# A change to a kernel

A Trainium2 kernel in raw Bass. Each change is traced through the code before it is run; then its result is given, and at the end why.

## The inputs

From the reference program:

~~~python
D_MODEL = 1024
BATCH = 1
SEQ = 128
DEPTH = 4
DEC_BATCH = 1
DEC_SEQ = 256
PAST_LEN = 128
GRID_W = 64
N_MIXERS = 4
Q_BLOCK = 128
RMS_EPS = 1e-6
ROPE_THETA = 10000.0
NEG_INF = -1e30
D_FF = 2816
FFN_RES = 0.5
N_MOD = 9
HEAD_DIM = 64
A_HEADS = 16
A_KV_HEADS = 4
A_WINDOW = 128
B_HEADS = 16
B_KV_HEADS = 4
C_HEADS = 16
C_Q_RANK = 384
C_KV_RANK = 256
C_NOPE = 64
C_ROPE = 32
C_V = 64
C_QK = C_NOPE + C_ROPE
D_HEADS = 16
NA_ROWS = 8
NA_COLS = 16
NA_QCOLS = 16
NA_KCOLS = 2 * NA_COLS
N_A = (DEPTH + 3) // 4
N_B = (DEPTH + 2) // 4
N_C = (DEPTH + 1) // 4
N_D = DEPTH // 4
kernel_name = 'hybrid_diffusion_interleaved_step'
~~~

The reference program's inputs, by name, type and shape:

~~~text
x_prompt: float32 [1, 128, 1024]
x_sample: float32 [1, 256, 1024]
cache_a_k: float32 [1, 1, 128, 4, 64]
cache_a_v: float32 [1, 1, 128, 4, 64]
cache_b_k: float32 [1, 1, 128, 4, 64]
cache_b_v: float32 [1, 1, 128, 4, 64]
cache_c_kv: float32 [1, 1, 128, 256]
cache_c_krope: float32 [1, 1, 128, 32]
cache_d_k: float32 [1, 1, 128, 16, 64]
cache_d_v: float32 [1, 1, 128, 16, 64]
c: float32 [1, 1024]
c_ctx: float32 [1024]
mod_w: float32 [4, 1024, 9216]
mod_b: float32 [4, 9216]
norm_ff1: float32 [4, 1024]
norm_mix: float32 [4, 1024]
norm_ff2: float32 [4, 1024]
ff1_w_gu: float32 [4, 1024, 5632]
ff1_w_down: float32 [4, 2816, 1024]
ff2_w_gu: float32 [4, 1024, 5632]
ff2_w_down: float32 [4, 2816, 1024]
a_w_qkv: float32 [1, 1024, 1536]
a_q_norm: float32 [1, 64]
a_k_norm: float32 [1, 64]
a_sink: float32 [1, 16]
a_w_o: float32 [1, 1024, 1024]
b_w_qkv: float32 [1, 1024, 1536]
b_q_norm: float32 [1, 64]
b_k_norm: float32 [1, 64]
b_w_o: float32 [1, 1024, 1024]
c_w_down: float32 [1, 1024, 672]
c_q_lnorm: float32 [1, 384]
c_kv_lnorm: float32 [1, 256]
c_w_uq: float32 [1, 384, 1536]
c_w_ukv: float32 [1, 256, 2048]
c_q_norm: float32 [1, 96]
c_k_norm: float32 [1, 96]
c_w_o: float32 [1, 1024, 1024]
d_w_qkv: float32 [1, 1024, 3072]
d_q_norm: float32 [1, 64]
d_k_norm: float32 [1, 64]
d_rpb: float32 [1, 16, 15, 31]
d_w_o: float32 [1, 1024, 1024]
~~~

## The kernel

This version passes the check below. Parts that the changes do not touch are left out, as marked.

~~~python
from contextlib import ExitStack
import numpy as np
import concourse.bass as bass
from concourse import mybir
ALU = mybir.AluOpType
ACT = mybir.ActivationFunctionType
AX = mybir.AxisListType
F32 = mybir.dt.float32
F32R = mybir.dt.float32r
P = 128
D = 1024
KD = D // P
N_CTX = 128
N_LAT = 256
N_TOK = N_CTX + N_LAT
TT = N_TOK // P
N_MOVE = N_TOK + 2
N_PAST = 128
D_FF = 2816
KF = D_FF // P
DEPTH = 4
N_STAGE = 3 * DEPTH
HD = 64
HEADS = 16
KV_HEADS = 4
GRID_W = 64
GRID_H = N_LAT // GRID_W
A_WINDOW = 128
C_Q_RANK, C_KV_RANK, C_ROPE, C_NOPE = 384, 256, 32, 64
KQ, KC = C_Q_RANK // P, C_KV_RANK // P
C_QK = C_NOPE + C_ROPE
C_DOWN = C_Q_RANK + C_KV_RANK + C_ROPE
NA_ROWS, NA_COLS = 8, 16
RPB_R, RPB_C = 2 * NA_ROWS - 1, 2 * NA_COLS - 1
RPB_PAD = GRID_W - NA_COLS
RPB_W = RPB_C + 2 * RPB_PAD
RMS_EPS = 1e-6
# ... lines 38 to 43 left out
DN_CHUNK = KF * P
WO_STEPS = KD // 2
# ... lines 46 to 53 stand in the diff
SLOT = QKV_CHUNK
N_PART = 9
SLAB_SLOTS = 3
BOOT_PARTS = 2
# ... lines 58 to 62 left out
LATE_SLABS = 3
B_NORM = 7
B_DN = (4, 5)
B_S = (0, 2)
B_PT = (4, 5)
# ... lines 68 to 72 left out
GROUPS = {"A": 4, "B": 4, "C": 8, "D": 8}
HPG = {"A": 4, "B": 4, "C": 2, "D": 2}
KVPG = {"A": 1, "B": 1, "C": 2, "D": 2}
def stage_kind(s):
    return "ABCD"[(s // 3) % 4] if s % 3 == 1 else "F"
# ... lines 78 to 85 left out
CB = chunk_base()
def slab_plan():
    plan, n, rows = {}, BOOT_PARTS * KD + LATE_SLABS, KD * N_PART * DEPTH
# ... lines 89 to 102 left out
def proj_tiles(kind):
    return 4 if kind == "C" else TT
def proj_bank(g, t):
    return (t, B_P - t, B_P)[min(g, 2)]
# ... lines 107 to 135 left out
class Count:
    def __init__(self, sem, start=0):
        self.sem, self.n, self.at = sem, start, {}
    def mark(self, key, times=1):
        self.at[key] = self.n
        self.n += times
    def after(self, key, i=0):
        return self.at[key] + i + 1
class Chain:
    def __init__(self, eng, s):
        self.eng, self.sem, self.base, self.per, self.i, self.local = eng, s, 0, 0, None, 0
# ... lines 147 to 149 left out
    def link(self, ins):
        ins.then_inc(self.sem, 1)
        self.local += 1
        self.eng.wait_ge(self.sem, self.value())
# ... lines 154 to 159 left out
    if kind in "AB":
# ... lines 161 to 164 left out
def build(nc, a, out):
    with ExitStack() as ctx:
        def sb(name, shape, dt=F32):
            return ctx.enter_context(nc.sbuf_tensor(name, shape, dt))[:]
        def sem(name):
            return ctx.enter_context(nc.semaphore(name))
        ps = ctx.enter_context(nc.psum_tensor("ps", [P, 8, 512], F32))[:]
        x = sb("x", [P, KD, N_TOK])
        h_hi = sb("h_hi", [P, KD, N_MOVE], F32R)
        h_lo = sb("h_lo", [P, KD, N_MOVE], F32R)
        w_raw = [sb(f"w_raw{i}", [P, SLOT]) for i in range(2)]
        w_hi = [sb(f"w_hi{i}", [P, SLOT], F32R) for i in range(2)]
        w_lo = [sb(f"w_lo{i}", [P, SLOT], F32R) for i in range(2)]
        ident = sb("ident", [P, P])
# ... lines 179 to 198 left out
        w_split_hi = Count(sem("w_split_hi"))
        w_split_lo = Count(sem("w_split_lo"), 2)
        w_used = Count(sem("w_used"), 2)
# ... lines 202 to 210 left out
        x_updated = Count(sem("x_updated"), 2)
# ... lines 212 to 226 left out
        h_ready = Count(sem("h_ready"))
        proj_made = Count(sem("proj_made"))
        raw_ready = Count(sem("raw_ready"))
        rsq_ready = Count(sem("rsq_ready"))
        hms_ready = Count(sem("hms_ready"))
        hrs_ready = Count(sem("hrs_ready"))
# ... lines 233 to 242 left out
        o_made = Count(sem("o_made"))
        ot_hi_ready = Count(sem("ot_hi_ready"))
# ... lines 245 to 250 stand in the diff
        c_hi_ready = sem("c_hi_ready")
        c_t_ready = sem("c_t_ready")
        bias_in = [sem("bias_in0"), sem("bias_in1")]
        out_done = sem("out_done")
        kv_out = sem("kv_out")
        pe_step, act_step, dve_step, pool_step = (sem(n) for n in ("pe_step", "act_step", "dve_step", "pool_step"))
# ... lines 257 to 259 left out
        for s in range(N_STAGE):
# ... lines 261 to 265 left out
            if kind == "F":
                for c in (act_ready, a_ready, u_ready, silu_ready, act_hi_ready, prod_ready):
                    c.mark(s, GU_STEPS)
                rbc_ready.mark(s)
# ... lines 270 to 278 stand in the diff
                    rsq_ready.mark((s, g))
                    hms_ready.mark((s, g))
                    hrs_ready.mark((s, g))
# ... lines 282 to 306 left out
        tiles = {}
        for kind in "FABCD":
            with ExitStack() as own:
# ... lines 310 to 328 left out
                if kind == "C":
# ... lines 330 to 334 left out
                    cdn = v["cdn"].rearrange("p t c -> p (t c)")
                    v["sqq"] = cdn[:, 0:6 * C_QK].rearrange("p (t h c) -> p t h c", t=TT, h=2)
                    v["sqk"] = cdn[:, 6 * C_QK:6 * C_QK + 8 * C_NOPE].rearrange("p (t h c) -> p t h c", t=4, h=2)
                    early = v["p"][2].rearrange("p h c -> p (h c)")
# ... lines 339 to 344 stand in the diff
                    v["cqT_lo"] = part("cqT_lo", [P, KQ, N_TOK], F32R)
                    v["ckT_hi"] = part("ckT_hi", [P, KC, N_TOK + N_PAST], F32R)
                    v["ckT_lo"] = part("ckT_lo", [P, KC, N_TOK + N_PAST], F32R)
# ... lines 348 to 395 left out
        slab, junk = tiles["F"]["slab"], tiles["F"]["junk"]
# ... lines 397 to 405 left out
        for kind in "ABCD":
# ... lines 407 to 410 left out
        n_down = {"A": 0, "B": 0, "C": 2, "D": 0}
# ... lines 412 to 418 left out
        def width(s, c):
            if c == CB[s + 1] - CB[s]:
                return width(s + 1, 0) if s + 1 < N_STAGE else 0
            if stage_kind(s) == "F":
                return GU_CHUNK if c < GU_STEPS else DN_CHUNK
            return chunk_src(s, c)[1]
# ... lines 425 to 430 left out
        def _(sp):
# ... lines 432 to 455 left out
            for s in range(N_STAGE):
                f = 2 * (s // 3) + (s % 3 == 2)
                if stage_kind(s) == "F":
                    for c in range(GU_STEPS + DN_STEPS):
# ... lines 460 to 465 left out
                        if c == 1 and s % 3 == 2:
                            sp.wait_ge(x_updated.sem, x_updated.after(s - 1, KD - 1))
                            sp.wait_ge(kv_out, kv_sent[s])
# ... lines 469 to 475 left out
                else:
                    for c in range(CB[s + 1] - CB[s]):
                        src, n = chunk_src(s, c)
                        load_w(CB[s] + c - c % 2, c % 2, n, src)
                        if c == 0:
# ... lines 481 to 489 stand in the diff
            pool.memset(neghalf[:], -0.5).then_inc(pool_step, 1)
            pool.wait_ge(pool_step, 2)
            def power(dst, src, ready, key, done):
                pool.wait_ge(ready.sem, ready.after(key))
                n = src.shape[1]
                pool.tensor_tensor(dst, src, neghalf[:, 0:n], ALU.pow).then_inc(done.sem, 1)
            for s in range(N_STAGE):
# ... lines 497 to 501 left out
                pool.wait_ge(w_used.sem, w_used.at[s])
# ... lines 503 to 506 left out
                def load_bias(g):
                    if g >= 2:
                        pool.wait_ge(max_ready.sem, max_ready.after((s, g - 2, 1)))
                    for rl in range(2):
                        for h in range(2):
                            src = a["d_rpb"]
                            at = ((2 * g + h) * RPB_R + 5 - rl) * RPB_W
# ... lines 514 to 516 left out
                                           ).then_inc(bias_in[g % 2], 16)
                if kind == "D":
# ... lines 519 to 534 stand in the diff
                        kw = KVPG[kind] * HD
                        pool.wait_ge(qn_ready.sem, qn_ready.after((s, g)))
                        key = v["kout"][:] if kind == "D" else v["qn"][:, 0, HPG[kind] * HD:HPG[kind] * HD + kw]
                        pool.dma_start(out[f"new_{kind.lower()}_k"][:, g * kw:(g + 1) * kw], key).then_inc(kv_out, 16)
                        pool.dma_start(out[f"new_{kind.lower()}_v"][:, g * kw:(g + 1) * kw],
                                       v["raw"][g % 4][:, 0, QKV_W - kw:QKV_W]).then_inc(kv_out, 16)
            pool.wait_ge(kv_out, kv_sent[N_STAGE - 1])
        @block.tensor
        def _(pe):
            chain = Chain(pe, pe_step)
            pe.sem_inc(w_used.sem, 2)
# ... lines 546 to 589 left out
            def dn_step(s, m, par, first=False):
                c = GU_STEPS + m
                pe.wait_ge(w_split_hi.sem, w_split_hi.after(s, c))
                pe.wait_ge(x_updated.sem, x_updated.at[s] + m - 1)
                if first:
                    pe.wait_ge(act_ready.sem, act_ready.after(s, KF - 3))
                for k in range(KF):
                    if first and k >= KF - 2:
                        pe.wait_ge(act_ready.sem, act_ready.after(s, k))
                    for y in (act_hi, act_lo):
                        pe.matmul(ps[:, B_DN[par], 0:N_TOK], w_hi[par][:, k * P:(k + 1) * P],
                                  y[:, k * N_TOK:(k + 1) * N_TOK], start=(k == 0 and y is act_hi), stop=False)
                pe.wait_ge(w_split_lo.sem, w_split_lo.after(s, c))
                for k in range(KF):
# ... lines 604 to 634 stand in the diff
                if t == 0 and k0 == 0:
                    pe.wait_ge(w_split_hi.sem, w_split_hi.after(s, c))
                    pe.wait_ge(w_split_lo.sem, w_split_lo.after(s, c))
                if g >= 2 and k0 == 0:
                    n = raw_ready.at[(s, g)] + t
                    pe.wait_ge(raw_ready.sem, n)
                project(s, g, t, range(k0, k1))
            def first_projection(s):
                kind = stage_kind(s)
# ... lines 644 to 652 stand in the diff
                kind = stage_kind(s)
                v = tiles[kind]
                g = p // per_pair(kind)
                pe.wait_ge(qn_ready.sem, qn_ready.after((s, g)))
                if p == 0:
                    pe.wait_ge(raw_ready.sem, raw_ready.after((s, 1), proj_tiles(kind) - 1))
                if p >= 2:
                    pe.wait_ge(pt_ready.sem, pt_ready.after((s, p - 2, 1), 1))
                for i, (what, n, w) in enumerate(qkt_types(kind, p)):
                    bank = B_PT[i % 2]
                    if i >= 2:
                        pe.wait_ge(qkt_ready.sem, qkt_ready.after((s, p), i - 2))
                    if kind == "C":
                        col = n + (2 if what == "k" else 0)
# ... lines 667 to 733 left out
                def turned(i, col):
                    return v["pt"][2 * (b % 2) + i][:, col:col + P]
# ... lines 736 to 761 left out
            def compress(s):
                v = tiles["C"]
                for c in range(2):
                    w = C_DOWN_COLS[c]
                    pe.wait_ge(w_split_hi.sem, w_split_hi.after(s, c))
                    pe.wait_ge(w_split_lo.sem, w_split_lo.after(s, c))
                    if c == 0:
                        for k in range(KD):
                            pe.wait_ge(h_ready.sem, h_ready.after(s, k))
                            for t in range(TT):
                                for i, (lh, rh) in enumerate(((h_hi, w_hi), (h_hi, w_lo), (h_lo, w_hi))):
                                    mm = pe.matmul(ps[:, C_BANKS[0][t], 0:w], lh[:, k, t * P:(t + 1) * P],
                                                   rh[0][:, k * w:(k + 1) * w],
                                                   start=(k == 0 and i == 0), stop=(k == KD - 1 and i == 2))
# ... lines 776 to 793 stand in the diff
                for c in range(2):
                    for k in range(KD):
# ... lines 796 to 807 left out
                rows = ident.rearrange("p (n c) -> p n c", n=4)[:, :, 0:2]
# ... lines 809 to 815 left out
            for s in range(N_STAGE):
# ... lines 817 to 835 left out
                            dn_step(s, i + par, par)
                    continue
# ... lines 838 to 846 stand in the diff
                    first, last = ahead(kind, b)
                    if b < BATCHES:
# ... lines 849 to 880 left out
        def _(act):
            chain = Chain(act, act_step)
            def split_hi(n, par, w):
                act.wait_ge(w_landed[par], landed(n))
                act.wait_ge(w_used.sem, n + par + 1)
                act.activation(w_hi[par][:, 0:w], w_raw[par][:, 0:w], ACT.Copy).then_inc(w_split_hi.sem, 1)
# ... lines 887 to 907 left out
            def square(s, m, par):
                act.wait_ge(x_updated.sem, x_updated.after(s, m))
                act.activation(sq[par][:, 0:N_TOK], x[:, m, :], ACT.Square).then_inc(sq_ready.sem, 1)
                if s % 3:
                    if s + 1 < N_STAGE:
                        next_hi(s + 1, m)
# ... lines 914 to 930 left out
            def raw(s, g, t):
# ... lines 932 to 934 left out
                if last:
                    act.wait_ge(w_used.sem, w_used.after(s, n_down[kind] + g))
                else:
                    act.wait_ge(proj_made.sem, proj_made.after((s, g), t))
                if t == 0 and g >= 4 and kind != "C":
                    act.wait_ge(kv_out, kv_sent[s, g - 4])
                bank = ps[:, proj_bank(g, t), :]
                if kind != "C":
# ... lines 943 to 950 stand in the diff
                kind = stage_kind(s)
                v = tiles[kind]
                act.wait_ge(raw_ready.sem, raw_ready.after((s, g), proj_tiles(kind) - 1))
                if kind != "C":
                    if g >= 1:
                        done = hms_ready if kind == "D" else qn_ready
                        act.wait_ge(done.sem, done.after((s, g - 1)))
                    nn = (HPG[kind] + KVPG[kind]) * HD
                    act.activation(v["nrm"][:], v["raw"][g % 4][:, :, 0:nn], ACT.Square).then_inc(rsq_ready.sem, 1)
                    return
                if g == 0:
# ... lines 962 to 968 stand in the diff
                v = tiles[kind]
                for i, (what, n, w) in enumerate(qkt_types(kind, p)):
                    act.wait_ge(qkt_made.sem, qkt_made.after((s, p), i))
                    dst = v["kt" if what == "k" else "qt"][0:w, n, :]
                    src = ps[0:w, B_PT[i % 2], 0:dst.shape[1]]
                    if kind in "AB":
                        act.activation(dst, src, ACT.Copy).then_inc(qkt_ready.sem, 1)
                    else:
                        j = 0 if what == "q" else 1
                        act.activation(dst, src, ACT.Copy, scale=v["gT"][0:w, j:j + 1]).then_inc(qkt_ready.sem, 1)
# ... lines 979 to 989 left out
            def latent_probabilities(s, b):
# ... lines 991 to 999 left out
                if kind == "A":
                    act.wait_ge(sink_shifted.sem, sink_shifted.after((s, p, x)))
                    ins = act.activation(st[:, 3, 0:n], st[:, 3, 0:n], ACT.Exp)
                ins.then_inc(exp_ready.sem, 1)
            def p_copy(s, b):
# ... lines 1005 to 1007 left out
                if b >= 2:
                    act.wait_ge(o_made.sem, o_made.at[(s, p, x)] - 1)
                for i in range(2):
                    act.wait_ge(pt_made.sem, pt_made.after((s, p, x), i))
                    act.activation(tiles[kind]["pt"][2 * (b % 2) + i][:, 0:w], ps[:, B_PT[i], 0:w],
                                   ACT.Copy).then_inc(pt_ready.sem, 1)
            def o_hi(s, p):
                act.wait_ge(o_made.sem, o_made.after((s, p, 1)))
                act.activation(turned_out(stage_kind(s), p)[0], ps[:, B_O, 0:N_TOK],
# ... lines 1017 to 1040 stand in the diff
                        act.wait_ge(ssq_ready.sem, ssq_ready.after(-1, m - 2))
                    act.activation(sq[m % 2][:, 0:N_TOK], x[:, m, :], ACT.Square).then_inc(sq_ready.sem, 1)
# ... lines 1043 to 1045 left out
            for c in range(2):
                act.activation(cond[:, c, :].rearrange("p (b c) -> p b c", b=2), ps[:, 2 * c:2 * c + 2, :],
                               ACT.Copy).then_inc(cond_ready, 1)
# ... lines 1049 to 1052 left out
            act.activation(boot_rows, ps[:, B_BOOT[0], 0:BOOT_W], ACT.Copy).then_inc(boot_rows_ready, 1)
            for m in range(KD):
                next_hi(0, m)
            for s in range(N_STAGE):
# ... lines 1057 to 1076 left out
                n_g, nd = GROUPS[kind], n_down[kind]
                last = proj_tiles(kind) - 1
                def split_chunk(c):
                    if width(s, c):
# ... lines 1081 to 1087 stand in the diff
                split_chunk(nd + 2)
                for t in range(last + 1):
# ... lines 1090 to 1092 left out
                for b in range(BATCHES + 3):
                    done = [[(g, t) for g, t, k0, k1, at_end in fills(kind, b) if k1 == KD and at_end == late]
# ... lines 1095 to 1122 left out
                    if half in (0, 1):
                        c = nd + n_g + 1
                        split_hi_half(CB[s] + c - c % 2, c % 2, width(s, c), half)
                    g, i = divmod(b, 2 * per_pair(kind))
# ... lines 1127 to 1136 stand in the diff
            for c in (w_split_lo, u_ready, act_ready, x_updated):
                dve.sem_inc(c.sem, 2)
            dve.sem_inc(ssq_ready.sem, 1)
            def split_lo(n, par, w):
                dve.wait_ge(w_split_hi.sem, n + par + 1)
                dve.tensor_tensor(w_lo[par][:, 0:w], w_raw[par][:, 0:w], w_hi[par][:, 0:w],
                                  ALU.subtract).then_inc(w_split_lo.sem, 1)
# ... lines 1144 to 1296 left out
            def head_sums(s, g):
                kind = stage_kind(s)
# ... lines 1299 to 1316 stand in the diff
                v = tiles[kind]
                if kind == "D":
                    return
                if kind == "C":
                    ctx = v["qraw"][g % 2][:, 0, :, C_NOPE:C_QK]
                    lat = v["qraw"][g % 2][:, 1:TT, :, C_NOPE:C_QK]
                    gain = v["g"][:, 0, C_NOPE:C_QK].unsqueeze(1).to_broadcast([P, 2, C_ROPE])
                    chain.link(dve.tensor_tensor(ctx, ctx, gain, ALU.mult))
                    pair = "p t h (e two) -> p t h e two"
                    sg = v["sg"].rearrange("p t (e two) -> p t e two", two=2)
                    for e in range(2):
                        by = sg[:, :, :, e].unsqueeze(2).to_broadcast([P, 2, 2, C_ROPE // 2])
                        chain.link(dve.tensor_tensor(v["rope"].rearrange(pair, two=2)[:, :, :, :, e],
                                                     lat.rearrange(pair, two=2)[:, :, :, :, 1 - e], by, ALU.mult))
                    chain.link(dve.tensor_tensor(lat, lat, v["cg"][:].unsqueeze(2).to_broadcast([P, 2, 2, C_ROPE]),
                                                 ALU.mult))
                    chain.link(dve.tensor_tensor(lat, lat, v["rope"][:], ALU.add))
                    return
                nn = (HPG[kind] + KVPG[kind]) * HD
                raw, z = v["raw"][g % 4][:, :, 0:nn], v["nrm"]
                pair = "p t (e two) -> p t e two"
                dve.tensor_tensor(z[:, 0, :], raw[:, 0, :], v["g"][:], ALU.mult)
                for e in range(2):
                    dve.tensor_tensor(v["rope"].rearrange(pair, two=2)[:, :, :, e],
                                      raw[:, 1:TT].rearrange(pair, two=2)[:, :, :, 1 - e],
# ... lines 1342 to 1347 stand in the diff
                qn = v["qn"]
                dve.wait_ge(hrs_ready.sem, hrs_ready.after((s, g)))
                if g >= 1:
# ... lines 1351 to 1360 stand in the diff
                                      ALU.mult).then_inc(qn_ready.sem, 1)
                    return
                if g >= 1:
                    dve.wait_ge(kv_out, kv_sent[s, g - 1])
                nh = HPG[kind] + KVPG[kind]
                src = v["raw"][g % 4][:, :, 0:nh * HD] if kind == "D" else v["nrm"][:]
                r = v["hrs"][:, 0:TT * nh].rearrange("p (t h) -> p t h", h=nh).unsqueeze(3)
                chain.link(dve.tensor_tensor(qn[:, :, 0:nh * HD].rearrange("p t (h d) -> p t h d", h=nh),
                                             src.rearrange("p t (h d) -> p t h d", h=nh),
                                             r.to_broadcast([P, TT, nh, HD]), ALU.mult))
                if kind == "D":
                    cols = slice(HPG[kind] * HD, nh * HD)
                    dve.tensor_tensor(v["kout"][:], qn[:, 0, cols], v["g"][:, cols], ALU.mult).then_inc(qn_ready.sem, 1)
                else:
                    dve.tensor_copy(qn[:, :, nh * HD:(nh + 1) * HD], qn[:, :, (nh - 1) * HD:nh * HD]
                                    ).then_inc(qn_ready.sem, 1)
            def rotary_key():
                v = tiles["C"]
# ... lines 1379 to 1431 left out
            def inverse(s, b):
# ... lines 1433 to 1442 left out
                parts = ([(0, P)] if x == 0 else []) + [(at, N_LAT + N_PAST)]
                for j, (col, w) in enumerate(parts):
                    part = pr[:, :, col:col + w]
                    ins = dve.tensor_tensor(part, part, r[:, 2 * j:2 * j + 2].unsqueeze(2).to_broadcast([P, 2, w]),
                                            ALU.mult)
                ins.then_inc(p_scaled.sem, 1)
            def o_lo(s, p):
                hi, lo = turned_out(stage_kind(s), p)
                dve.wait_ge(ot_hi_ready.sem, ot_hi_ready.after((s, p)))
# ... lines 1452 to 1481 stand in the diff
            chain.link(dve.memset(rbc[:, N_TOK:N_MOVE], 1.0))
            bias_and_scale()
# ... lines 1484 to 1489 left out
            for s in range(N_STAGE):
# ... lines 1491 to 1508 left out
                n_g, nd, per = GROUPS[kind], n_down[kind], per_pair(kind)
                def split_chunk(c):
                    if width(s, c):
                        split_lo(CB[s] + c - c % 2, c % 2, width(s, c))
# ... lines 1513 to 1523 stand in the diff
                    g, i = divmod(b, 2 * per)
                    norm_next = g + 1 < n_g
# ... lines 1526 to 1550 left out
                for c in range(WO_STEPS):
                    for b in range(2):
                        m = 2 * c + b
                        if b == 0:
# ... lines 1555 to 1563 stand in the diff
    def arr(name):
        return np.asarray(inputs[name])
    def rows(w, *shape):
# ... lines 1567 to 1587 left out
        parts = [w[:, :, i:i + n].reshape(KD, P, groups, n // groups)
                 for i, n in ((0, nq), (nq, nk), (nq + nk, nk))]
        return np.concatenate(parts, axis=3).transpose(2, 1, 0, 3).reshape(groups, P, QKV_CHUNK)
# ... lines 1591 to 1601 left out
    for kind in "ab":
# ... lines 1603 to 1637 left out
    first = np.clip(qc - NA_COLS // 2, 0, GRID_W - NA_COLS)
# ... lines 1639 to 1645 left out
    arrays, ins = {}, {}
# ... lines 1647 to 1649 left out
        ins[name] = nc.dram_tensor(f"in_{name}", v.shape, F32, kind="ExternalInput").ap()
# ... lines 1651 to 1661 left out
~~~

## The check

Each version is built for the chip and then run in the instruction-level simulator with its race detector on. The run must end, and the outputs must be finite and agree with the reference within bounds. A version can fail by a data race, a semaphore race, a deadlock, NaN or inf, wrong values, a read of memory that it has not written, or a refusal by the build. The simulator fills memory that was never written with NaN and refuses most reads of bytes that still belong to an earlier tile.

## Change 1, to the kernel above

~~~diff
--- before.py
+++ after.py
@@ -46,8 +46,8 @@
 WO_CHUNK = KD * 2 * P
 QKV_W = 384
 QKV_CHUNK = KD * QKV_W
-C_BANKS = ((0, 1, 2), (3, 6, 7))
-CT_BANKS = (0, 1, 2, 3, 5)
+C_BANKS = ((0, 1, 2), (3, 4, 5))
+CT_BANKS = (0, 1, 2, 3, 4)
 C_DOWN_COLS = (C_Q_RANK, C_KV_RANK + C_ROPE)
 C_UQ_W, C_UKV_W = 2 * C_QK, 2 * 2 * HD
 C_UP_CHUNK = KQ * C_UQ_W + KC * C_UKV_W
@@ -245,6 +245,11 @@
         ot_ready = Count(sem("ot_ready"))
         wo_half = Count(sem("wo_half"))
         c_raw_ready = sem("c_raw_ready")
+        c_kv_made = sem("c_kv_made")
+        c_q_made = sem("c_q_made")
+        c_q_sq_ready = sem("c_q_sq_ready")
+        c_q_ms_ready = Count(sem("c_q_ms_ready"))
+        c_q_rs_ready = Count(sem("c_q_rs_ready"))
         c_rstd_ready = Count(sem("c_rstd_ready"))
         c_norm_ready = Count(sem("c_norm_ready"))
         c_t_made = sem("c_t_made")
@@ -270,9 +275,11 @@
                 shift_hi_ready.mark(s)
             else:
                 if kind == "C":
-                    for key in ("ms", "kr", "cq"):
+                    for key in ("q ms", "q", "kv ms", "kr", "kv"):
                         c_norm_ready.mark(key)
-                    c_rstd_ready.mark("ms")
+                    for c in (c_rstd_ready, c_q_ms_ready, c_q_rs_ready):
+                        c.mark("q ms")
+                    c_rstd_ready.mark("kv ms")
                 for g in range(GROUPS[kind]):
                     proj_made.mark((s, g), proj_tiles(kind) - 1)
                     raw_ready.mark((s, g), proj_tiles(kind))
@@ -339,6 +346,8 @@
                     v["cache"] = early[:, 0:KC * N_PAST].rearrange("p (k t) -> p k t", k=KC)
                     v["kr"] = early[:, KC * N_PAST:KC * N_PAST + 4 * C_ROPE].rearrange("p (t c) -> p t c", t=4)
                     v["junk"] = v["p"][0][:, 0, 0:C_Q_RANK]
+                    v["sq0"] = v["p"][0].rearrange("p h c -> p (h c)")[:, C_Q_RANK:C_Q_RANK + 6 * C_QK].rearrange(
+                        "p (t h c) -> p t h c", t=TT, h=2)
                     v["cms"] = part("cms", [P, 2, TT])
                     v["crs"] = part("crs", [P, 2, TT])
                     v["cqT_hi"] = part("cqT_hi", [P, KQ, N_TOK], F32R)
@@ -481,9 +490,10 @@
                             for n in last_slabs:
                                 load_slab(n)
                             last_slabs = []
-            sp.wait_ge(x_updated.sem, x_updated.after(N_STAGE - 1, KD - 1))
-            sp.dma_start(out["y"], x[:]).then_inc(out_done, 16)
-            sp.wait_ge(out_done, 16)
+            for m in range(KD):
+                sp.wait_ge(x_updated.sem, x_updated.after(N_STAGE - 1, m))
+                sp.dma_start(out["y"][:, m, :], x[:, m, :]).then_inc(out_done, 16)
+            sp.wait_ge(out_done, 16 * KD)
         @block.gpsimd
         def _(pool):
             pool.memset(ones[:], 1.0).then_inc(pool_step, 1)
@@ -519,16 +529,20 @@
                     load_bias(0)
                     load_bias(1)
                 if kind == "C":
-                    power(v["crs"].rearrange("p a b -> p (a b)"), v["cms"].rearrange("p a b -> p (a b)"),
-                          c_norm_ready, "ms", c_rstd_ready)
-                    pool.wait_ge(c_norm_ready.sem, c_norm_ready.after("cq"))
+                    for c, key in enumerate(("q ms", "kv ms")):
+                        power(v["crs"][:, c, :], v["cms"][:, c, :], c_norm_ready, key, c_rstd_ready)
+                    pool.wait_ge(c_norm_ready.sem, c_norm_ready.after("kv"))
                     pool.wait_ge(mixer_in, n_loads[kind])
                     for name, src in (("new_c_kv", v["cdn"][:, 0, C_Q_RANK:C_Q_RANK + C_KV_RANK]),
                                       ("new_c_krope", v["cdn"][:, 0, C_Q_RANK + C_KV_RANK:C_DOWN])):
                         pool.dma_start(out[name], src).then_inc(kv_out, 16)
                 for g in range(GROUPS[kind]):
                     nh = {"A": 15, "B": 15, "C": 14, "D": 12}[kind]
-                    power(v["hrs"][:, 0:nh], v["hms"][:, 0:nh], hms_ready, (s, g), hrs_ready)
+                    at = 0
+                    if kind == "C" and g == 0:
+                        at = 2 * TT
+                        power(v["hrs"][:, 0:at], v["hms"][:, 0:at], c_q_ms_ready, "q ms", c_q_rs_ready)
+                    power(v["hrs"][:, at:nh], v["hms"][:, at:nh], hms_ready, (s, g), hrs_ready)
                     if kind == "D" and 1 <= g and g + 1 < GROUPS[kind]:
                         load_bias(g + 1)
                     if kind != "C":
@@ -604,31 +618,22 @@
                     mm = pe.matmul(ps[:, B_DN[par], 0:N_TOK], w_lo[par][:, k * P:(k + 1) * P],
                                    act_hi[:, k * N_TOK:(k + 1) * N_TOK], start=False, stop=(k == KF - 1))
                 mm.then_inc(w_used.sem, 1)
-            def split_product(bank, cols, left, right, n, rows=P):
-                for k in range(n):
-                    for i, (lh, rh) in enumerate(((0, 0), (0, 1), (1, 0))):
-                        mm = pe.matmul(ps[0:rows, bank, cols[0]:cols[1]], left(lh, k), right(rh, k),
-                                       start=(k == 0 and i == 0), stop=(k == n - 1 and i == 2))
-                return mm
             def project(s, g, t, ks):
                 kind = stage_kind(s)
-                v = tiles[kind]
+                if kind == "C":
+                    if t < TT:
+                        up(s, g, t, "q")
+                    done(s, g, t, up(s, g, t, "kv"))
+                    return
                 par = (n_down[kind] + g) % 2
-                rh = (w_hi[par], w_lo[par])
-                if kind != "C":
-                    parts = [((h_hi, h_lo), 0, QKV_W, 0, KD)]
-                else:
-                    parts = [((v["ckT_hi"], v["ckT_lo"]), KQ * C_UQ_W, C_UKV_W, C_UQ_W, KC)]
-                    if t < TT:
-                        parts = [((v["cqT_hi"], v["cqT_lo"]), 0, C_UQ_W, 0, KQ)] + parts
-                for lh, at, w, col, n in parts:
-                    for k1 in range(n) if kind == "C" else ks:
-                        for i, (x1, x2) in enumerate(((0, 0), (0, 1), (1, 0))):
-                            mm = pe.matmul(ps[:, proj_bank(g, t), col:col + w], lh[x1][:, k1, t * P:(t + 1) * P],
-                                           rh[x2][:, at + k1 * w:at + (k1 + 1) * w],
-                                           start=(k1 == 0 and i == 0), stop=(k1 == n - 1 and i == 2))
-                if kind == "C" or ks[-1] == KD - 1:
-                    mm.then_inc(*((w_used.sem, 1) if t == proj_tiles(kind) - 1 else (proj_made.sem, 1)))
+                rh = (w_hi, w_lo)
+                for k in ks:
+                    for i, (x1, x2) in enumerate(((h_hi, 0), (h_hi, 1), (h_lo, 0))):
+                        mm = pe.matmul(ps[:, proj_bank(g, t), 0:QKV_W], x1[:, k, t * P:(t + 1) * P],
+                                       rh[x2][par][:, k * QKV_W:(k + 1) * QKV_W],
+                                       start=(k == 0 and i == 0), stop=(k == KD - 1 and i == 2))
+                if ks[-1] == KD - 1:
+                    done(s, g, t, mm)
             def projection(s, g, t, k0=0, k1=KD, late=False):
                 kind = stage_kind(s)
                 c = n_down[kind] + g
@@ -644,9 +649,8 @@
                 c = n_down[kind]
                 pe.wait_ge(w_split_hi.sem, w_split_hi.after(s, c))
                 pe.wait_ge(w_split_lo.sem, w_split_lo.after(s, c))
-                for k in (None,) if kind == "C" else range(KD):
-                    if k is not None:
-                        pe.wait_ge(h_ready.sem, h_ready.after(s, k))
+                for k in range(KD):
+                    pe.wait_ge(h_ready.sem, h_ready.after(s, k))
                     for t in range(proj_tiles(kind)):
                         project(s, 0, t, (k,))
             def turn_qk(s, p):
@@ -776,18 +780,54 @@
                         mm.then_inc(w_used.sem, 1)
                         continue
                     for t in range(TT):
-                        mm = split_product(
-                            C_BANKS[c][t], (0, w),
-                            lambda i, k: (h_hi, h_lo)[i][:, k, t * P:(t + 1) * P],
-                            lambda i, k: (w_hi, w_lo)[i][c][:, k * w:(k + 1) * w], KD)
-                    mm.then_inc(w_used.sem, 1)
-                pe.wait_ge(c_norm_ready.sem, c_norm_ready.after("cq"))
-                for n in range(KQ + KC):
+                        for k in range(KD):
+                            if t == TT - 1 and k == KD // 2:
+                                turn_latent(range(KQ), "q")
+                            for i, (lh, rh) in enumerate(((h_hi, w_hi), (h_hi, w_lo), (h_lo, w_hi))):
+                                mm = pe.matmul(ps[:, C_BANKS[1][t], 0:w], lh[:, k, t * P:(t + 1) * P],
+                                               rh[1][:, k * w:(k + 1) * w],
+                                               start=(k == 0 and i == 0), stop=(k == KD - 1 and i == 2))
+                        mm.then_inc(*((c_kv_made, 1) if t < TT - 1 else (w_used.sem, 1)))
+            def turn_latent(rows, what):
+                pe.wait_ge(c_norm_ready.sem, c_norm_ready.after(what))
+                for n in rows:
                     for t in range(TT):
                         mm = pe.transpose(ps[:, CT_BANKS[n], t * P:(t + 1) * P],
-                                          v["cdn"][:, t, n * P:(n + 1) * P], ident[:])
+                                          tiles["C"]["cdn"][:, t, n * P:(n + 1) * P], ident[:])
                     mm.then_inc(c_t_made, 1)
-                pe.wait_ge(c_t_ready, KQ + KC + 1)
+            def first_groups(s):
+                nd = n_down["C"]
+                for g in range(2):
+                    pe.wait_ge(w_split_hi.sem, w_split_hi.after(s, nd + g))
+                    pe.wait_ge(w_split_lo.sem, w_split_lo.after(s, nd + g))
+                    if g == 0:
+                        pe.wait_ge(c_t_ready, KQ)
+                    for t in range(TT if g == 0 else 1):
+                        mm = up(s, g, t, "q")
+                        if g == 0:
+                            mm.then_inc(c_q_made, 1)
+                turn_latent(range(KQ, KQ + KC), "kv")
+                up(s, 1, 1, "q")
+                pe.wait_ge(c_t_ready, KQ + 1 + KC)
+                for t in range(4):
+                    done(s, 0, t, up(s, 0, t, "kv"))
+                up(s, 1, 2, "q")
+                for t in range(4):
+                    done(s, 1, t, up(s, 1, t, "kv"))
+            def up(s, g, t, what):
+                v = tiles["C"]
+                par = (n_down["C"] + g) % 2
+                lh, at, w, col, n = ((v["cqT_hi"], v["cqT_lo"]), 0, C_UQ_W, 0, KQ) if what == "q" else (
+                    (v["ckT_hi"], v["ckT_lo"]), KQ * C_UQ_W, C_UKV_W, C_UQ_W, KC)
+                rh = (w_hi, w_lo)
+                for k in range(n):
+                    for i, (x1, x2) in enumerate(((0, 0), (0, 1), (1, 0))):
+                        mm = pe.matmul(ps[:, proj_bank(g, t), col:col + w], lh[x1][:, k, t * P:(t + 1) * P],
+                                       rh[x2][par][:, at + k * w:at + (k + 1) * w],
+                                       start=(k == 0 and i == 0), stop=(k == n - 1 and i == 2))
+                return mm
+            def done(s, g, t, mm):
+                mm.then_inc(*((w_used.sem, 1) if t == proj_tiles(stage_kind(s)) - 1 else (proj_made.sem, 1)))
             def boot_rows_of_modulation():
                 pe.wait_ge(consts_in, 16)
                 pe.wait_ge(cond_t_ready, 2)
@@ -838,9 +878,11 @@
                 n_g = GROUPS[kind]
                 if kind == "C":
                     compress(s)
-                first_projection(s)
-                for t in range(proj_tiles(kind)):
-                    projection(s, 1, t)
+                    first_groups(s)
+                else:
+                    first_projection(s)
+                    for t in range(proj_tiles(kind)):
+                        projection(s, 1, t)
                 turn_qk(s, 0)
                 pe.wait_ge(mixer_in, n_loads[kind])
                 for b in range(BATCHES + 3):
@@ -943,8 +985,8 @@
                     act.activation(v["raw"][g % 4][:, t, :], bank[:, 0:QKV_W], ACT.Copy).then_inc(raw_ready.sem, 1)
                     return
                 kv = bank[:, C_UQ_W:C_UQ_W + C_UKV_W].rearrange("p (h x d) -> p h x d", h=2, x=2)
-                if t < TT:
-                    act.activation(v["qraw"][g % 2][:, t].rearrange("p h d -> p (h d)"), bank[:, 0:C_UQ_W], ACT.Copy)
+                if t < TT and g:
+                    raw_queries(g, t)
                 act.activation(v["v"][g % 4][:, t, :].rearrange("p (h d) -> p h d", h=2), kv[:, :, 1, :], ACT.Copy)
                 act.activation(v["kraw"][g % 2][:, t], kv[:, :, 0, :], ACT.Copy).then_inc(raw_ready.sem, 1)
             def squares_of(s, g):
@@ -962,7 +1004,7 @@
                     act.wait_ge(kv_out, kv_sent[s, 0])
                 else:
                     act.wait_ge(hms_ready.sem, hms_ready.after((s, g - 1)))
-                act.activation(v["sqq"], v["qraw"][g % 2][:], ACT.Square)
+                    act.activation(v["sqq"], v["qraw"][g % 2][:], ACT.Square)
                 act.activation(v["sqk"], v["kraw"][g % 2][:], ACT.Square).then_inc(rsq_ready.sem, 1)
             def qk_copies(s, p):
                 kind = stage_kind(s)
@@ -1017,24 +1059,43 @@
                                ACT.Copy).then_inc(ot_hi_ready.sem, 1)
             def compress(s):
                 v = tiles["C"]
-                for c in range(2):
-                    if c == 1:
-                        split_hi(CB[s] + 2, 0, width(s, 2))
-                    act.wait_ge(w_used.sem, w_used.after(s, c))
+                def down(c, t):
                     w, at = C_DOWN_COLS[c], C_Q_RANK * c
-                    for t in range(TT):
-                        chain.link(act.activation(v["cdn"][:, t, at:at + w], ps[:, C_BANKS[c][t], 0:w], ACT.Copy))
-                    for t in range(TT):
-                        w = (C_Q_RANK, C_KV_RANK)[c]
-                        chain.link(act.activation(v["junk"][:, 0:w], v["cdn"][:, t, at:at + w], ACT.Square,
-                                                  accum_out=v["cms"][:, c, t:t + 1]))
-                act.sem_inc(c_raw_ready, 1)
-                for n in range(KQ + KC):
+                    src, n = ps[:, C_BANKS[c][t], :], (C_Q_RANK, C_KV_RANK)[c]
+                    act.activation(v["cdn"][:, t, at:at + w], src[:, 0:w], ACT.Copy)
+                    chain.link(act.activation(v["junk"][:, 0:n], src[:, 0:n], ACT.Square,
+                                              accum_out=v["cms"][:, c, t:t + 1]))
+                def turned(n):
                     act.wait_ge(c_t_made, n + 1)
                     dst = v["cqT_hi"][:, n, :] if n < KQ else v["ckT_hi"][:, n - KQ, 0:N_TOK]
                     act.activation(dst, ps[:, CT_BANKS[n], 0:N_TOK], ACT.Copy).then_inc(c_hi_ready, 1)
+                act.wait_ge(w_used.sem, w_used.after(s, 0))
+                for t in range(TT):
+                    down(0, t)
+                act.sem_inc(c_raw_ready, 1)
                 act.wait_ge(mixer_in, n_loads["C"])
                 act.activation(v["ckT_hi"][:, :, N_TOK:N_TOK + N_PAST], v["cache"][:], ACT.Copy).then_inc(c_hi_ready, 1)
+                split_hi(CB[s] + 2, 0, width(s, 2))
+                for t in range(TT - 1):
+                    act.wait_ge(c_kv_made, t + 1)
+                    down(1, t)
+                for n in range(KQ):
+                    turned(n)
+                act.wait_ge(w_used.sem, w_used.after(s, 1))
+                down(1, TT - 1)
+                act.sem_inc(c_raw_ready, 1)
+                split_hi(CB[s] + 2, 1, width(s, 3))
+                for t in range(TT):
+                    act.wait_ge(c_q_made, t + 1)
+                    raw_queries(0, t)
+                chain.link(act.activation(v["sq0"], v["qraw"][0][:], ACT.Square))
+                act.sem_inc(c_q_sq_ready, 1)
+                for n in range(KQ, KQ + KC):
+                    turned(n)
+            def raw_queries(g, t):
+                v = tiles["C"]
+                return act.activation(v["qraw"][g % 2][:, t].rearrange("p h d -> p (h d)"),
+                                      ps[:, proj_bank(g, t), 0:C_UQ_W], ACT.Copy)
             def squares():
                 for m in range(KD):
                     if m >= 2:
@@ -1081,7 +1142,6 @@
                         split_hi(CB[s] + c - c % 2, c % 2, width(s, c))
                 if kind == "C":
                     compress(s)
-                    split_chunk(nd + 1)
                 for t in range(last + 1):
                     raw(s, 0, t)
                 squares_of(s, 0)
@@ -1127,10 +1187,10 @@
                     if i == 2 * per_pair(kind) - 1 and g + 2 < n_g:
                         squares_of(s, g + 2)
                 for c in range(WO_STEPS):
-                    for b in range(2):
-                        square(s, 2 * c + b, b)
+                    square(s, 2 * c, 0)
                     if c < WO_STEPS - 1:
                         split_chunk(nd + n_g + c + 2)
+                    square(s, 2 * c + 1, 1)
         @block.vector
         def _(dve):
             chain = Chain(dve, dve_step)
@@ -1299,18 +1359,19 @@
                 v = tiles[kind]
                 dve.wait_ge(rsq_ready.sem, rsq_ready.after((s, g)))
                 if kind == "C":
-                    for z, n, at in ((v["sqq"], 6, 0), (v["sqk"], 8, 6)):
+                    for z, n, at in ((v["sqq"], 6, 0), (v["sqk"], 8, 6))[1 if g == 0 else 0:]:
                         chain.link(dve.tensor_reduce(v["hms"][:, at:at + n].rearrange("p (t h) -> p t h", h=2), z,
                                                      AX.X, ALU.add))
                     k = v["hms"][:, 6:14].rearrange("p (t h) -> p t h", h=2)
                     chain.link(dve.tensor_tensor(k, k, v["krsq"][:].unsqueeze(2).to_broadcast([P, 4, 2]), ALU.add))
-                    n, width = 14, C_QK
+                    first, n, width = 6 if g == 0 else 0, 14, C_QK
                 else:
+                    first = 0
                     nh = HPG[kind] + KVPG[kind]
                     n, width = TT * nh, HD
                     chain.link(dve.tensor_reduce(v["hms"][:, 0:n].rearrange("p (t h) -> p t h", h=nh),
                                                  v["nrm"].rearrange("p t (h d) -> p t h d", h=nh), AX.X, ALU.add))
-                hms = v["hms"][:, 0:n]
+                hms = v["hms"][:, first:n]
                 dve.tensor_scalar(hms, hms, 1.0 / width, RMS_EPS, ALU.mult, ALU.add).then_inc(hms_ready.sem, 1)
             def rotate_heads(s, g):
                 kind = stage_kind(s)
@@ -1342,6 +1403,12 @@
                                       v["sg"].rearrange(pair, two=2)[:, :, :, e], ALU.mult)
                 chain.link(dve.tensor_tensor(z[:, 1:TT], raw[:, 1:TT], v["cg"][:], ALU.mult))
                 chain.link(dve.tensor_tensor(z[:, 1:TT], z[:, 1:TT], v["rope"][:], ALU.add))
+            def by_latent_head(at, n, w):
+                return tiles["C"]["hrs"][:, at:at + n].rearrange("p (t h) -> p t h", h=2).unsqueeze(3).to_broadcast(
+                    [P, n // 2, 2, w])
+            def scale_queries(g):
+                v = tiles["C"]
+                dve.tensor_tensor(v["qn"][:, 0:TT, 0:2, :], v["qraw"][g % 2][:], by_latent_head(0, 6, C_QK), ALU.mult)
             def scale_heads(s, g):
                 kind = stage_kind(s)
                 v = tiles[kind]
@@ -1351,10 +1418,9 @@
                     p = g * per_pair(kind) - 1
                     dve.wait_ge(qkt_made.sem, qkt_made.after((s, p), len(qkt_types(kind, p)) - 1))
                 if kind == "C":
-                    def by(at, n, w):
-                        return v["hrs"][:, at:at + n].rearrange("p (t h) -> p t h", h=2).unsqueeze(3).to_broadcast(
-                            [P, n // 2, 2, w])
-                    dve.tensor_tensor(qn[:, 0:TT, 0:2, :], v["qraw"][g % 2][:], by(0, 6, C_QK), ALU.mult)
+                    if g:
+                        scale_queries(g)
+                    by = by_latent_head
                     dve.tensor_tensor(qn[:, :, 2:4, 0:C_NOPE], v["kraw"][g % 2][:], by(6, 8, C_NOPE), ALU.mult)
                     dve.tensor_tensor(qn[:, :, 2:4, C_NOPE:C_QK],
                                       v["krr"][:].unsqueeze(2).to_broadcast([P, 4, 2, C_ROPE]), by(6, 8, C_ROPE),
@@ -1452,30 +1518,43 @@
                 dve.tensor_tensor(lo, ps[:, B_O, 0:N_TOK], hi, ALU.subtract).then_inc(ot_ready.sem, 1)
             def compress(s):
                 v = tiles["C"]
-                split_lo(CB[s] + 2, 0, width(s, 2))
-                dve.wait_ge(c_raw_ready, 1)
-                for c, n in enumerate((C_Q_RANK, C_KV_RANK)):
-                    ins = dve.tensor_scalar(v["cms"][:, c, :], v["cms"][:, c, :], 1.0 / n, RMS_EPS, ALU.mult, ALU.add)
-                    if c == 0:
-                        chain.link(ins)
-                ins.then_inc(c_norm_ready.sem, 1)
-                dve.tensor_copy(v["kr"][:, 0:TT, :], v["cdn"][:, :, C_Q_RANK + C_KV_RANK:C_DOWN]
-                                ).then_inc(c_norm_ready.sem, 1)
-                dve.wait_ge(c_rstd_ready.sem, 1)
-                for c, (i, j) in enumerate(((0, C_Q_RANK), (C_Q_RANK, C_Q_RANK + C_KV_RANK))):
+                def mean(c, n, key):
+                    dve.wait_ge(c_raw_ready, c + 1)
+                    dve.tensor_scalar(v["cms"][:, c, :], v["cms"][:, c, :], 1.0 / n, RMS_EPS, ALU.mult,
+                                      ALU.add).then_inc(c_norm_ready.sem, 1)
+                def normed(c, i, j, key):
+                    dve.wait_ge(c_rstd_ready.sem, c_rstd_ready.after(key))
                     for t in range(TT):
                         ins = dve.scalar_tensor_tensor(out=v["cdn"][:, t, i:j], in0=v["cdn"][:, t, i:j],
                                                        scalar=v["crs"][:, c, t:t + 1], in1=v["gd"][:, i:j],
                                                        op0=ALU.mult, op1=ALU.mult)
-                ins.then_inc(c_norm_ready.sem, 1)
-                for n in range(KQ + KC):
-                    dve.wait_ge(c_hi_ready, n + 1)
+                    ins.then_inc(c_norm_ready.sem, 1)
+                def turned(n):
+                    dve.wait_ge(c_hi_ready, n + 2)
                     hi, lo = ((v["cqT_hi"][:, n, :], v["cqT_lo"][:, n, :]) if n < KQ else
                               (v["ckT_hi"][:, n - KQ, 0:N_TOK], v["ckT_lo"][:, n - KQ, 0:N_TOK]))
                     dve.tensor_tensor(lo, ps[:, CT_BANKS[n], 0:N_TOK], hi, ALU.subtract).then_inc(c_t_ready, 1)
-                dve.wait_ge(c_hi_ready, KQ + KC + 1)
+                mean(0, C_Q_RANK, "q ms")
+                normed(0, 0, C_Q_RANK, "q ms")
+                split_lo(CB[s] + 2, 0, width(s, 2))
+                for n in range(KQ):
+                    turned(n)
                 dve.tensor_tensor(v["ckT_lo"][:, :, N_TOK:N_TOK + N_PAST], v["cache"][:],
                                   v["ckT_hi"][:, :, N_TOK:N_TOK + N_PAST], ALU.subtract).then_inc(c_t_ready, 1)
+                mean(1, C_KV_RANK, "kv ms")
+                dve.tensor_copy(v["kr"][:, 0:TT, :], v["cdn"][:, :, C_Q_RANK + C_KV_RANK:C_DOWN]
+                                ).then_inc(c_norm_ready.sem, 1)
+                split_lo(CB[s] + 2, 1, width(s, 3))
+                normed(1, C_Q_RANK, C_Q_RANK + C_KV_RANK, "kv ms")
+                dve.wait_ge(c_q_sq_ready, 1)
+                hms = v["hms"][:, 0:2 * TT]
+                chain.link(dve.tensor_reduce(hms.rearrange("p (t h) -> p t h", h=2), v["sq0"], AX.X, ALU.add))
+                dve.tensor_scalar(hms, hms, 1.0 / C_QK, RMS_EPS, ALU.mult, ALU.add).then_inc(c_q_ms_ready.sem, 1)
+                for n in range(KQ, KQ + KC):
+                    turned(n)
+                rotate_heads(s, 0)
+                dve.wait_ge(c_q_rs_ready.sem, c_q_rs_ready.after("q ms"))
+                scale_queries(0)
                 rotary_key()
             dve.memset(cond_t[:], 0.0).then_inc(cond_t_ready, 1)
             chain.link(dve.memset(ssq[:], 0.0))
@@ -1513,11 +1592,14 @@
                 mixer_constants(s)
                 if kind == "C":
                     compress(s)
-                    split_chunk(nd + 1)
-                head_sums(s, 0)
-                split_chunk(nd + 2)
-                rotate_heads(s, 0)
-                scale_heads(s, 0)
+                    head_sums(s, 0)
+                    scale_heads(s, 0)
+                    split_chunk(nd + 2)
+                else:
+                    head_sums(s, 0)
+                    split_chunk(nd + 2)
+                    rotate_heads(s, 0)
+                    scale_heads(s, 0)
                 if kind == "D":
                     head_bias(s, 0)
                 for b in range(BATCHES + 3):
@@ -1555,9 +1637,9 @@
                             residual(s, m, wo_bank(m), wo_half.sem, wo_half.after(s, c))
                         else:
                             residual(s, m, wo_bank(m), w_used.sem, w_used.after(s, nd + n_g + c))
+                            if c < WO_STEPS - 1:
+                                split_chunk(nd + n_g + c + 2)
                         add_squares(s, m, b)
-                    if c < WO_STEPS - 1:
-                        split_chunk(nd + n_g + c + 2)
 def kernel(**inputs):
     import concourse.bacc as bacc
     from concourse.bass_utils import run_bass_kernel_spmd
~~~

### Trace

1. The diff in order.
 - C_BANKS[1] becomes (3,4,5) and CT_BANKS becomes 0..4.
 - Five semaphores are new. The `c_norm_ready` keys become q ms, q, kv ms, kr, kv, and `c_rstd_ready` gets two marks.
 - `sq0` is a view of `p[0]`.
 - SP stores y in 8 pieces.
 - Pool splits the C powers.
 - PE: `project` is rewritten; `turn_latent`, `first_groups`, `up`, `done` are new.
 - ACT: `raw` drops the queries of group 0; `squares_of` drops `sqq` for group 0; `compress` is reordered; the WO squares are interleaved with `split_chunk`.
 - DVE: `head_sums` starts at column 6 for C group 0; `scale_queries` is new; `compress` and the WO order change.

2. Do banks 4 and 5 still hold live data at compress? The printed earlier user is `B_DN = (4, 5)`, read by the residual of the previous F stage. PE waits `h_ready` for all eight k in the c=0 loop, and h needs the norm over the finished x. The c=1 matmuls follow, so that user closes. Any other owner in the left-out bank constants cannot be checked.

3. Bank walk through C. c=0 fills 0,1,2. c=1 fills 3, 4, 5; t=0 and t=1 raise `c_kv_made` to 1 and 2, and t=2 raises `w_used`. ACT reads bank 3 after 1 and bank 4 after 2, while PE is in the next bank. At t=2, k=4 PE transposes into 0,1,2 after `c_norm_ready` "q", which DVE gives after `c_raw_ready`>=1, raised after the chained `down(0, t)`. Does the transpose harm the open sum in bank 5? The Trainium skill's PSUM page limits the clearing of written bits to the bank written; 0,1,2 are not 5.

4. `first_groups`: `c_t_ready`>=3 comes before the queries of group 0 go into 0,1,2. DVE increments it in order n=0,1,2 and then for the cache, so 3 means all three banks have been read. Group 1 uses `B_P - t`. `B_P` is not printed; groups 0 and 1 each need four banks for C and are both outstanding, so only 7 gives the disjoint 7,6,5,4. Bank 7 was written at this point by the old C_BANKS too, and its norm use precedes `h_ready`. The KV transposes go to 3 and 4, whose `down(1, 0)` and `down(1, 1)` reads precede `c_raw_ready`=2, hence "kv". Bank 5 (group 1, t=2) was read by `down(1, 2)` before the same signal.

5. Can the kv half written into bank 0 meet ACT's `raw_queries(0, 0)` on columns 0:192? PE waits `c_t_ready`>=6. The sixth comes from DVE after `c_hi_ready`=6, the last `turned` on ACT, which stands after all three `raw_queries` and the chained Square. That orders them. The kv start=True clears bits only after the q sum has been finished and read. In group 1, q and kv share banks 7,6,5, but each q sum is complete before kv starts, and ACT reads only after `proj_made` or `w_used`.

6. Counters. `c_hi_ready`: cache 1, q 2..4, kv 5..6; DVE waits n+2, so 2..4 and 5..6. DVE's cache subtraction follows the wait for 4, beyond 1. `c_norm_ready`: mean 1, q 2, mean 3, kr 4, kv 5, in the order of the marks. `c_rstd_ready`: 1, 2. With DEPTH 4 only s=7 is C, so the raw constants are met once. `proj_made` gets three increments per group and `w_used` one at t=3, as marked.

7. Deadlock? ACT: down(0), cache, split of chunk 2, down(1,0..1), turned 0..2, wait for chunk 1. PE raises `c_t_made` inside t=2 before finishing chunk 1, and DVE's "q" needs only ACT's first signal and Pool. DVE's chunk 2 low split needs ACT's high split, placed before the `turned` calls. ACT's split of chunk 3 waits CB+4, which with start 2 is the use of chunk 1. `c_q_made` needs chunk 2 and `c_t_ready` 3. PE then needs chunk 3's low split: DVE issues it after mean(1), before waiting `c_q_sq_ready`. Pool waits "kv" and then serves `c_q_ms_ready`; DVE gives both in that order. The chain runs forward with no cycle.

8. `sq0`: flat columns 384 to 384+576=960. `early` puts the cache and kr in `p[2]`, and the probabilities need parts of 128 and 384 columns for two heads, so `p[0]` holds at least 1024. `junk` is columns 0:384, disjoint. ACT writes `sq0` chained, then `sem_inc`; DVE reads after 1. `p[0]` is rewritten only by probabilities, which need `qn_ready`, later on DVE.

9. Does rotation overwrite queries before squaring? `rotate_heads(s, 0)` stands after the `c_q_sq_ready` wait. `scale_queries(0)` follows a linked add and the `c_q_rs_ready` wait; its write into `qn` precedes the `then_inc` of `scale_heads`. `hms` 0:6 goes through `c_q_ms_ready`, and 6:14 through `hms_ready`. Pool writes the same two ranges of `hrs`, so all 14 columns are filled.

10. `sqk` of group 0 overlays cdn 576:1088, which includes new_c_kv and krope bytes. ACT still waits `kv_sent[s, 0]`, and the kv transposes were awaited via `c_t_made`. `sqq` at g=1 waits for group 0's `hms_ready`. Rotary helper lines are left out; they still run before `head_sums`. `gd` relies on `mixer_constants`, whose body is not printed; its place before `compress` is unchanged.

11. WO tail. ACT: square(2c), split of c+2, square(2c+1). DVE: residual(2c), add_squares(2c), residual(2c+1), split_lo, add_squares(2c+1). split_lo needs the high split, which needs `w_used` of chunk c and square(2c), both available. add_squares(2c+1) needs the square that follows ACT's split. No loop. Reuse of `sq[0]` for 2c+2 needs `x_updated` of 2c+2, issued after add_squares(2c).

12. Output: eight stores, each after `x_updated.after(.., m)`, with a final wait of 128=16*8. The DMA page warns against partial waits on a shared semaphore; only the full total is used. The slices are within x's shape.

13. Removed `split_product` has no printed remaining caller. `up` keeps the old offsets: q 0..KQ*192, kv after it. The operand types stay F32R matmuls into PSUM.

14. The riskiest access is the kv projection into banks 0..3 beside ACT's early query reads; `pe.wait_ge(c_t_ready, KQ + 1 + KC)` orders it. Remaining doubt sits in unprinted bank constants and helper bodies. The forecast is that the version runs through with correct values.

Verdict before the run: it passes the check (chance of passing: 80 in 100).

### Result

The version failed with a data race.

~~~text
RaceCondition: Single-core race (core 0)
READ(C_qraw0) without proper synchronization with prior op WRITE(C_qraw0) which is Activation instruction #973, but this READ is only synchronized with Activation instructions through #971.
Prior Instruction I-11864 : ACT Activation wait:S[c_q_made]>=1 out=[dt.float32@C_qraw0_set:[[576, 128], [1, 192]]] in=[dt.float32@ps_set:[[4096, 128], [1, 192]], 0, 1, 0] func=ActivationFunctionType.Copy 
Current Instruction I-11869 : ACT Activation out=[dt.float32@C_p0_set+384:[[1024, 128], [1, 576]]] in=[dt.float32@C_qraw0_set:[[576, 128], [1, 576]], 0, 1, 0] func=ActivationFunctionType.Square  update:S[act_step]++1
~~~

## Trying a fix

Both sides of the race are ACT instructions. The prior one, #973, is the first `raw_queries(0, t)`: it waits `c_q_made`>=1 and writes 192 columns of `C_qraw0`. The current one is the Square into `sq0`, which reads all 576 columns and raises `act_step`. ACT is known complete only through #971, likely the linked Square of `down(1, TT - 1)`; #972 then fits `split_hi(CB[s] + 2, 1, width(s, 3))`. Change 1 set this off by calling `raw_queries(0, t)` bare: its result is neither marked nor awaited, and `chain.link` on the Square waits only afterwards. Formerly `squares_of` waited `raw_ready` first, as groups from 1 on still do. This repair awaits all three copies before the Square; linking each returned instruction does so where they are made.

~~~diff
--- before.py
+++ after.py
@@ -1088,5 +1088,5 @@
                 for t in range(TT):
                     act.wait_ge(c_q_made, t + 1)
-                    raw_queries(0, t)
+                    chain.link(raw_queries(0, t))
                 chain.link(act.activation(v["sq0"], v["qraw"][0][:], ACT.Square))
                 act.sem_inc(c_q_sq_ready, 1)
~~~

Each copy now raises `act_step`, and ACT waits for that count before going on, so the Square starts after all 576 columns are written. The waits depend only on copies whose `c_q_made` counts PE gives without needing anything later from ACT, so no cycle arises. Three more counts on `act_step` rest on the left-out body of `Chain.value`. A second fault in the reordered C stage, in left-out helpers or shared memory, remains the larger risk. Chance of passing: 83 in 100.

The patched version passed the check.

The run confirms that awaiting ACT's own copies closes the race and that no second fault shows in the check; the patched version was not run on a chip. The patch cures the fault and keeps the reordering. It orders slightly more than needed: ACT now also waits between the copies, where a link on the last one would likely do, since `raw` marks only its third activation with `raw_ready`. That variant was not run.

## Why change 1 failed

The deciding rule, as the race detector applies it, is that a read needs, even on the writer's own engine, an earlier wait or an explicit drain that covers the write's completion, a wait either on the write's own increment or on one ordered after it. `chain.link` waits after the instruction that it is given, so on the reader it orders later work and not the read. Before the change, the wait on `raw_ready` in `squares_of` stood between the copies and the Square.

The Trainium skill's VectorE page says the pipeline drain does not protect a same-engine read after a write. It measured a stale ScalarE accumulator output and a stale VectorE tile tail. The Square here starts its read at the oldest columns, so harm on a chip is possible but unsettled, and it was not run there.

The trace in hindsight. Step 8 left the gap. It says "ACT writes `sq0` chained, then `sem_inc`; DVE reads after 1", which checks only the output of the Square. Its input `v["qraw"][0][:]` was never traced back to the three copies printed directly above it. About that input, step 9 then asked only whether DVE rotated the queries too early. Step 14 inherited the gap: it placed the most risk, and the remaining doubt, elsewhere, and its forecast that the version runs through was false.

Two printed places would have shown the fault. In the kernel before the change, `squares_of` read `qraw` behind `act.wait_ge(raw_ready.sem, raw_ready.after((s, g), proj_tiles(kind) - 1))`, a wait on ACT's own increments. Moving the group 0 query Square into `compress` left that wait behind. The new `down` in the same hunk avoids the hazard by squaring `src[:, 0:n]` from PSUM and not the fresh `cdn` copy.

Step 7's order of events across engines holds, and the patched version keeps it, but an absence of deadlock says nothing about this pair.

To carry over. When a read is moved next to its writer on the same ScalarE queue, check that a wait or an explicit drain before the read covers the writer's completion, a wait through the writer's own increment or one ordered after it. A link placed on the reader does not supply it, nor does a wait on another engine's semaphore whose increment, like those of `c_q_made` here, is not ordered after the write.
